# A change to a kernel

A Trainium2 kernel in raw Bass. Each change is traced through the code before it is run; then its result is given, and at the end why.

## The inputs

From the reference program:

~~~python
D_MODEL = 1024
BATCH = 1
SEQ = 512
DEPTH = 2
DEC_BATCH = 8
DEC_SEQ = 4
PAST_LEN = 2048
PAGE_SIZE = 128
N_HEADS = 8
N_KV_HEADS = 2
HEAD_DIM = D_MODEL // N_HEADS
KV_GROUP = N_HEADS // N_KV_HEADS
ROT_DIM = HEAD_DIM // 4
IDX_HEADS = 8
IDX_DIM = 64
IDX_ROT = IDX_DIM // 4
TOPK_MAX = 256
CONV_CH = D_MODEL
CONV_W = 3
D_FF = 4 * D_MODEL
N_META = 16
ROPE_THETA = 500000.0
QBLK = 128
LN_EPS = 1e-5
ALPHA = (2 * DEPTH) ** 0.25
BETA = (8 * DEPTH) ** -0.25
Q_W = N_HEADS * HEAD_DIM
KV_W = N_KV_HEADS * HEAD_DIM
IQ_W = IDX_HEADS * IDX_DIM
SPLITS = (Q_W, KV_W, KV_W, IQ_W, IDX_DIM, IDX_HEADS, CONV_CH, CONV_CH, CONV_CH, D_MODEL, D_MODEL)
P_TOTAL = Q_W + 2 * KV_W + IQ_W + IDX_DIM + IDX_HEADS + 3 * CONV_CH + 2 * D_MODEL
kernel_name = 'dsa_shortconv_gated_hybrid_step'
_drawn_inputs = setup_inputs
def setup_inputs(seed: int = 0) -> dict:
    key = jax.random.key(seed)
    ks = jax.random.split(key, 24)
    n_pages = PAST_LEN // PAGE_SIZE
    n_pool = (DEC_BATCH * n_pages * 5) // 4
    f32 = jnp.float32
    nrm = lambda k, s: jax.random.normal(k, s, f32)
    perm = jax.random.permutation(ks[0], n_pool)[:DEC_BATCH * n_pages]
    return {
        'x_prompt': nrm(ks[1], (BATCH, SEQ, D_MODEL)),
        'x_sample': nrm(ks[2], (DEC_BATCH, DEC_SEQ, D_MODEL)),
        'cache_k': nrm(ks[3], (DEPTH, n_pool, PAGE_SIZE, N_KV_HEADS, HEAD_DIM)),
        'cache_v': nrm(ks[4], (DEPTH, n_pool, PAGE_SIZE, N_KV_HEADS, HEAD_DIM)),
        'cache_idx_k': nrm(ks[5], (DEPTH, n_pool, PAGE_SIZE, IDX_DIM)),
        'state_conv': nrm(ks[6], (DEPTH, DEC_BATCH, CONV_W - 1, CONV_CH)),
        'page_table': perm.reshape(DEC_BATCH, n_pages).astype(jnp.int32),
        'meta_tokens': nrm(ks[7], (N_META, D_MODEL)),
        'w_in': nrm(ks[8], (DEPTH, D_MODEL, P_TOTAL)) * D_MODEL ** -0.5,
        'conv_w': nrm(ks[9], (DEPTH, CONV_W, CONV_CH)) * CONV_W ** -0.5,
        'w_attn_out': nrm(ks[10], (DEPTH, Q_W, D_MODEL)) * Q_W ** -0.5,
        'w_conv_out': nrm(ks[11], (DEPTH, CONV_CH, D_MODEL)) * CONV_CH ** -0.5,
        'w_o': nrm(ks[12], (DEPTH, D_MODEL, D_MODEL)) * (D_MODEL ** -0.5 * BETA),
        'ln1_g': 1.0 + 0.02 * nrm(ks[13], (DEPTH, D_MODEL)),
        'ln1_b': 0.02 * nrm(ks[14], (DEPTH, D_MODEL)),
        'w_up': nrm(ks[15], (DEPTH, D_MODEL, D_FF)) * D_MODEL ** -0.5,
        'w_down': nrm(ks[16], (DEPTH, D_FF, D_MODEL)) * (D_FF ** -0.5 * BETA),
        'ln2_g': 1.0 + 0.02 * nrm(ks[17], (DEPTH, D_MODEL)),
        'ln2_b': 0.02 * nrm(ks[18], (DEPTH, D_MODEL)),
    }
def setup_inputs(seed=0):
    import zlib
    import numpy as np
    out = dict(_drawn_inputs(seed))
    spreads = {}
    factors = {}
    for name, (base, spread) in spreads.items():
        noise = np.random.default_rng([zlib.crc32(name.encode()), seed]).standard_normal(out[name].shape)
        drawn = base * np.exp(spread * noise) if base else spread * noise
        out[name] = __import__('jax').numpy.asarray(drawn.astype(out[name].dtype))
    for name, factor in factors.items():
        out[name] = (out[name] * factor).astype(out[name].dtype)
    return out
~~~

## The kernel

This version passes the check below. Parts that the changes do not touch are left out, as marked.

~~~python
from contextlib import ExitStack, contextmanager
import concourse.bass as bass
from concourse import mybir
F32 = mybir.dt.float32
F32R = mybir.dt.float32r
BF16 = mybir.dt.bfloat16
I32 = mybir.dt.int32
U32 = mybir.dt.uint32
ACT = mybir.ActivationFunctionType
ALU = mybir.AluOpType
AX_X = mybir.AxisListType.X
P = 128
DM = 1024
KC = DM // P
DEPTH = 2
SEQ, N_META = 512, 16
RP = SEQ + N_META
NB, NS = 8, 4
RS = NB * NS
R = RP + RS
RH = R // 2
HEADS, KVH, HD = 8, 2, 128
# ... lines 23 to 27 left out
PAST, PAGE = 2048, 128
NPG = PAST // PAGE
TPP = PAST // P
KEYS_S = PAST + RS
# ... lines 32 to 34 left out
NG = DFF // DM
P_TOTAL = 7240
COL_Q, COL_K, COL_V, COL_QI, COL_KI = 0, 1024, 1280, 1536, 2048
# ... lines 38 to 48 left out
PTILES = TILES[:5]
# ... lines 50 to 56 left out
ORDER = (4, 0, 1, 2, 3)
# ... lines 58 to 67 left out
def apart(eng, started):
    eng.sem_inc(started, 1)
class Chain:
    def __init__(self, eng, sem, started):
        self.eng, self.sem, self.started, self.base, self.k = eng, sem, started, 0, 0
# ... lines 73 to 93 left out
def trunk_program(nc, a):
    with ExitStack() as ctx:
        def sb(name, shape, dt):
            return ctx.enter_context(nc.sbuf_tensor(name, shape, dt))
# ... lines 98 to 101 left out
        def at(name, shape, dt, off):
            return nc.alloc_sbuf_tensor_at(name, shape, dt, offset=off)
        BIG = KC * R * 4
        X = sb("X", [P, KC, R], F32)
        off_axh, off_axl, off_ahh, off_ahl = (arena(n, BIG) for n in ("r_axh", "r_axl", "r_ahh", "r_ahl"))
        AXh, AXl = at("AXh", [P, KC, R], F32R, off_axh), at("AXl", [P, KC, R], F32R, off_axl)
# ... lines 108 to 113 stand in the diff
        Q = at("Q", [P, KC, R], F32, off_q)
        SD = at("SD", [P, R], F32, off_q)
        RSTD = at("RSTD", [P, R], F32, off_q + 4 * R)
        XS, SS = at("XS", [P, R], F32, off_q + 8 * R), at("SS", [P, R], F32, off_q + 12 * R)
        off_sg = arena("r_sg", BIG)
        SG = at("SG", [P, KC, R], F32, off_sg)
# ... lines 120 to 138 left out
        KI, KD = at("KI", [P, R], F32, off_u + 8960), at("KD", [P, R], F32, off_u + 11200)
# ... lines 140 to 142 left out
        PP = [at(f"PP{i}", [P, RP], F32, off_u + 6688 + 2112 * i) for i in range(2)]
        PPT = [at(f"PPT{i}", [P, w], F32, off_u + 10912 + 2048 * i) for i, w in enumerate((512, 384))]
        MS = at("MS", [RS, KEYS_S], BF16, off_u)
# ... lines 146 to 148 left out
        NAT = [at(f"NAT{i}", [P, DM], F32, off_u + 4096 * i) for i in range(2)]
# ... lines 150 to 162 left out
        TKS = at("TKS", [RS, KEYS_S], F32, o)
        PS_S = at("PS_S", [P, KEYS_S], F32, off_m)
        O_S = at("O_S", [P, KV_W], F32, off_m + 8320)
        VT = at("VT", [P, KVH, R], F32, off_m)
        PALL = at("PALL", [P, P], F32, off_m + 1024)
        SCN = at("SCN", [P, P], F32, off_m + 2 * 4 * R)
        QIh = [at(f"QIh{c}", [P, RP], F32R, off_m + (8 * R + 4 * P + 4 * RP * c if c < 3 else 0)) for c in range(4)]
        SELF = at("SELF", [RS, 2, P], F32, off_m)
        SQ = at("SQ", [P, KC, RH], F32, off_m)
# ... lines 172 to 174 left out
        ident = sb("ident", [P, P], F32)
        identb = sb("identb", [P, P], BF16)
        caus = sb("caus", [P, P], F32)
        causb = sb("causb", [P, P], BF16)
        ones = sb("ones", [P, P], F32)
        selb = sb("selb", [RS, 2, P], BF16)
        expand = sb("expand", [P, P], F32)
        pick = sb("pick", [P, 2, RS], F32)
        newok = sb("newok", [RS, RS], F32)
# ... lines 184 to 187 left out
        WIB = sb("WIB", [P, 2, RS], F32)
# ... lines 189 to 192 left out
        top = sb("top", [P, 4, 8], F32)
        st = sb("st", [P, 16], F32)
        stp = sb("stp", [P, 2, 4], F32)
        eps, one = sb("eps", [P, 1], F32), sb("one", [P, 1], F32)
        PS = [ctx.enter_context(nc.psum_tensor(f"PS{s}", [P, 2, 512], F32)) for s in range(2)]
# ... lines 198 to 203 stand in the diff
        hi_done = [sem(f"hi_done{s}") for s in range(2)]
        lo_done = [sem(f"lo_done{s}") for s in range(2)]
        mm_done = [sem(f"mm_done{s}") for s in range(6)]
        half_mm, half_ea, half_ed, v1_ev = sem("half_mm"), sem("half_ea"), sem("half_ed"), sem("v1_ev")
        hid_ready = sem("hid_ready")
        evac_done = [sem(f"evac_done{s}") for s in range(2)]
# ... lines 210 to 217 stand in the diff
        qi_split = sem("qi_split")
        ki_t, ki_e, wi_mm, wib_ready = sem("ki_t"), sem("ki_e"), sem("wi_mm"), sem("wib_ready")
        kv_t, kv_e = sem("kv_t"), sem("kv_e")
        out_small = sem("out_small")
        out_k, out_v = [sem(f"out_k{i}") for i in range(2)], sem("out_v")
# ... lines 223 to 244 left out
        w_in_v = a["w_in"].rearrange("l (c p) n -> l p c n", p=P)
# ... lines 246 to 251 left out
        def rope_swap(half):
            return [(j + half) % (2 * half) if j < 2 * half else j for j in range(32)]
        @block.sync
        def _(sp):
            def load(s, n, src):
                sp.wait_ge(lo_done[s], n + 1)
# ... lines 258 to 269 stand in the diff
                for j, n in enumerate(("ln1_g", "ln1_b", "ln2_g", "ln2_b")):
                    sp.dma_start(PALL[56 * l + 8 * j:56 * l + 8 * j + 8, :],
# ... lines 272 to 285 stand in the diff
                load(0, use(0, 1), wcol(w_in_v, l, COL_QI + 2 * P))
                load(1, use(1, 1), wcol(w_in_v, l, COL_QI + 3 * P))
                load(0, use(0, 2), wcol(w_in_v, l, COL_KI))
                load(1, use(1, 2), wcol(w_in_v, l, COL_K))
                load(0, use(0, 3), wcol(w_in_v, l, COL_K + P))
                load(1, use(1, 3), wcol(w_in_v, l, COL_V))
                load(0, use(0, 4), wcol(w_in_v, l, COL_V + P))
                with sp.Fori(0, 4) as i:
                    for s in range(2):
                        load(s, l * USES[s] + (phase_use(s, QH) + i), wcol(w_in_v, l, COL_Q + s * P + i * (2 * P)))
                with sp.Fori(0, 4) as i:
                    for s in range(2):
                        load(s, l * USES[s] + (phase_use(s, GA) + i), wcol(w_in_v, l, COL_GA + s * P + i * (2 * P)))
                with sp.Fori(0, KC) as c:
                    for k, col in enumerate((COL_H, COL_CG, COL_BG, COL_GB)):
                        s, n = gate_use(k, c)
                        load(s, l * USES[s] + n, wcol(w_in_v, l, c * P + col))
                for name, ph in (("w_conv_out", CONV), ("w_attn_out", AO), ("w_o", WO)):
                    with sp.Fori(0, 4) as i:
                        for s in range(2):
                            load(s, l * USES[s] + (phase_use(s, ph) + i), wcol(w_views[name], l, s * P + i * (2 * P)))
                with sp.Fori(0, NG) as g:
                    with sp.Fori(0, 4) as i:
                        for s in range(2):
                            load(s, l * USES[s] + g * 8 + i + phase_use(s, MLP),
                                 wcol(w_views["w_up"], l, g * DM + i * (2 * P) + s * P))
                    with sp.Fori(0, 4) as i:
                        for s in range(2):
                            load(s, l * USES[s] + g * 8 + i + phase_use(s, MLP + 1),
                                 wcol(w_down_v, l * NG + g, i * (2 * P) + s * P))
                if l + 1 < DEPTH:
                    for s in range(2):
                        load(s, use(s, USES[s]), wcol(w_in_v, l + 1, COL_QI + P * s))
        @block.gpsimd
        def _(pool):
            def rest(s, n, slot):
                pool.wait_ge(hi_done[s], n + 1)
                pool.tensor_tensor(WL[slot][:, :, :], ST[s][:, :, :], WH[slot][:, :, :].bitcast(F32),
                                   ALU.subtract).then_inc(lo_done[s], 1)
# ... lines 325 to 330 left out
            for l in range(DEPTH):
                if l == 0:
                    pool.wait_ge(setup_t, 6)
# ... lines 334 to 343 left out
                pool.wait_ge(a_ready, l * READY + 16)
# ... lines 345 to 358 left out
                def gather(g, h, rows):
                    for b4 in range(4):
                        b = 4 * g + b4
                        pool.indirect_dma_start(KVB[h][b4][:].rearrange("p t d -> p (t d)"), None, rows,
# ... lines 363 to 390 left out
                def column_rests(ph, slots):
                    for t, slot in enumerate(slots):
# ... lines 393 to 400 left out
        def _(pe):
# ... lines 402 to 408 left out
            def unit(s, u, e, hi, lo, ready=None, slot=None, out=None, after=a_ready):
                slot, out = s if slot is None else slot, PS[s] if out is None else out
# ... lines 411 to 413 left out
                for k in range(KC):
                    if ready is not None:
                        pe.wait_ge(after, ready + k)
                    for x, y in ((WH[slot], hi), (WL[slot], hi), (WH[slot], lo)):
                        for h in range(2):
                            mm = pe.matmul(out[:, h, 0:RH], x[:, k, :], y[:, k, RH * h:RH * h + RH],
# ... lines 420 to 422 left out
            def half_unit(i, s, u, slot, ev, hi, lo, ready=None):
# ... lines 424 to 428 left out
                for k in range(KC):
                    if ready is not None:
                        pe.wait_ge(a_ready, ready + k)
                    mm = products(HALF[i % 4], slot, hi, lo, k, RH * h, RH * h + RH)
# ... lines 433 to 436 left out
            def half_mean(q):
                pe.wait_ge(xs_ready, q + 1)
                h = q % 2
                pe.matmul(PB[:, 2 * h, 0:RH], ones[:, :], XS[:, RH * h:RH * h + RH], start=True, stop=True
                          ).then_inc(ln_sum, 1)
            def half_var(q):
                pe.wait_ge(ln_red, q + 1)
# ... lines 444 to 460 stand in the diff
                    return l * USES[s] + n
                x0 = l * READY + 1
                def p1_half(i):
                    j = i % 6
                    ev = (half_ea, l * 24 + i - 3) if i > 3 else (half_ed, l * 24 + i - 3) if l > 0 else None
                    half_unit(i, j % 2, use(j % 2, j // 2), P1_SLOT[j], ev, AXh, AXl,
                              ready=x0 + KC * (i // 6) if j == 0 else None)
                for i in range(6):
                    p1_half(i)
                    if l > 0 and i == 0:
# ... lines 471 to 476 stand in the diff
                unit(0, use(0, 3), l * PAIR_USES, AXh, AXl, slot=2)
                pe.wait_ge(half_ea, l * 24 + 12)
                unit(1, use(1, 3), l * PAIR_USES, AXh, AXl, slot=4)
                unit(0, use(0, 4), None, AXh, AXl, slot=5, out=PB[:, 2:4, :])
                apart(pe, started)
                with pe.Fori(0, 4) as i:
                    for s in range(2):
                        unit(s, l * USES[s] + i + phase_use(s, QH), l * PAIR_USES + i + slot_use(QH), AXh, AXl)
                pe.wait_ge(ki_ready, l + 1)
                apart(pe, started)
                for t, (c0, n) in enumerate(TILES):
                    tr = pe.transpose(PB[0:n, 0, 80 * t:80 * t + 72], KI[0:72, c0:c0 + n], ident[0:72, 0:72])
                tr.then_inc(ki_t, 1)
                pe.matmul(PB[:, 1, 0:RS], expand[ID:ID + IH, :], KI[ID:ID + IH, RP:R], start=True, stop=True)
                pe.wait_ge(state_in, l * 16 + 16)
                pe.transpose(PB[:, 1, P:2 * P], SCN[:, :], ident[:, :]).then_inc(wi_mm, 1)
# ... lines 493 to 496 left out
                for t, (c0, n) in enumerate(TILES):
                    if t >= 2:
                        pe.wait_ge(kv_e, l * 6 + t - 1)
                    for h in range(KVH):
                        pe.transpose(PB[0:n, 2 + t % 2, P * h:P * h + P], KT[:, h, c0:c0 + n], ident[:, :])
                        tr = pe.transpose(PB[0:n, 2 + t % 2, 256 + P * h:256 + P * h + P], VT[:, h, c0:c0 + n],
                                          ident[:, :])
                    tr.then_inc(kv_t, 1)
# ... lines 505 to 508 left out
                for r in range(1, 5):
                    c0, n = PTILES[r]
                    for h in range(IH):
# ... lines 512 to 517 left out
                        hp = slice(ID * (h % 2), ID * (h % 2) + ID)
                        for k0 in range(0, KW[r], 512):
                            k1 = min(k0 + 512, KW[r])
                            for i, (x, y) in enumerate(((QIh[h // 2], KDh), (QIl[:, h // 2], KDh), (QIh[h // 2], KDl))):
                                mm = pe.matmul(PS[j % 2][0:n, k0 // 512, 0:k1 - k0], x[hp, c0:c0 + n], y[hp, k0:k1],
# ... lines 523 to 530 left out
                def ik_transposes(t):
# ... lines 532 to 534 left out
                    for i in range(4):
                        tok = 8 * jh + 2 * i
                        tr = pe.transpose(PB[:, j, P * i:P * i + P],
                                          IKB[g][:, j, tok:tok + 2, :].rearrange("p t d -> p (t d)"), ident[:, :])
                    tr.then_inc(kit_t, 1)
                for t in range(4):
                    ik_transposes(t)
                for q in range(4):
# ... lines 543 to 548 left out
                    for par in range(2):
                        for j in range(4):
                            mm = pe.matmul(PS[par][32 * j:32 * j + 32, jh, :],
# ... lines 552 to 564 left out
                for par in range(2):
                    for jh in range(2):
                        col = 512 * (2 * par + jh)
                        for g in range(2):
                            pe.matmul(PS[par][0:RS, jh, :], WIB[:, g, :], RELU_S[g][:, col:col + 512],
                                      start=(g == 0), stop=(g == 1))
                for g in range(2):
                    mm = pe.matmul(PB[0:RS, 1, 0:RS], WIB[:, g, :], RELU_S[g][:, PAST:KEYS_S],
# ... lines 573 to 576 left out
                with pe.Fori(0, 4) as i:
                    for s in range(2):
                        unit(s, l * USES[s] + i + phase_use(s, GA), l * PAIR_USES + i + slot_use(GA), AXh, AXl)
                pe.wait_ge(tks_ready, l + 1)
                pe.wait_ge(mp_ready, l + 1)
                for n in range(KVH):
                    apart(pe, started)
                    with pe.Fori(0, GRP) as i:
                        c = i + GRP * n
                        H = l * HEADS + c
                        def gate(k):
                            s, u = gate_use(k, c)
                            unit(s, l * USES[s] + u, l * PAIR_USES + gate_slot_use(k, c), AXh, AXl)
                        def p_logits(i):
                            r = ORDER[i]
                            c0, m = PTILES[r]
# ... lines 593 to 601 left out
                        def p_transposes(i):
# ... lines 603 to 608 left out
                            for kt in range(keys(r)):
                                k1 = min(P, KW[r] - P * kt)
                                tr = pe.transpose(PB[0:k1, 2, m * kt:m * kt + m], PP[i % 2][0:m, P * kt:P * kt + k1],
                                                  ident[0:m, 0:m])
                            tr.then_inc(pp_t, 1)
# ... lines 614 to 648 left out
                pe.transpose(PB[0:16, 0, P:2 * P], CSO[:, 16:18, :].rearrange("p r c -> p (r c)"),
                             ident[:, :]).then_inc(cso_t, 1)
# ... lines 651 to 662 left out
                for g in range(2):
                    def evacuated(t):
                        pe.wait_ge((kt_ea, kt_ed)[t % 2], l * 32 + 16 * g + t // 2 + 1)
                    def k_transposes(t):
# ... lines 667 to 672 left out
                        for j in range(4):
                            tr = pe.transpose(banks[t % 3][:, P * j:P * j + P],
                                              KVB[c // 2][b4][:, 4 * (c % 2) + j, HD * n:HD * n + HD], ident[:, :])
                        tr.then_inc(kt_t, 1)
# ... lines 677 to 705 left out
                    def pt_transposes(c):
# ... lines 707 to 710 left out
                        for j in range(w):
                            tr = pe.transpose(banks[c % 3][0:kn, P * j:P * j + P],
                                              PS_S[:, 512 * c + P * j:512 * c + P * j + kn], ident[:, :])
                        tr.then_inc(pt_t, 1)
                    for c in range(3):
                        pt_transposes(c)
                    for c in range(5):
# ... lines 718 to 720 left out
                        for j in range(w):
                            for b4 in range(4):
# ... lines 723 to 725 left out
                                vv = KVB[c // 2][b4][:, 4 * (c % 2) + j, :] if c < 4 else VN[0:RS, 5, :]
# ... lines 727 to 732 left out
                    for n in range(KVH):
                        tr = pe.transpose(PS[1][:, 1, P * n:P * n + P], O_S[:, HD * n:HD * n + HD], ident[:, :])
                    tr.then_inc(ot_t, 1)
                apart(pe, started)
                with pe.Fori(0, 4) as i:
                    for s in range(2):
                        unit(s, l * USES[s] + i + phase_use(s, AO), l * PAIR_USES + i + slot_use(AO), AXh, AXl,
# ... lines 740 to 746 left out
                def up_halves(i0, i1):
                    for i in range(i0, i1):
                        t = i % 6
                        half_unit(i, t % 2, use(t % 2, phase_use(t % 2, MLP) + t // 2), tail[t],
                                  (half_ea, l * 24 + 9 + i) if i > 3 else (half_ed, l * 24 + 9 + i), AXh, AXl,
# ... lines 752 to 768 left out
                for s in range(2):
                    pe.wait_ge(half_ea, l * 24 + 22 + 2 * s)
                    unit(s, use(s, phase_use(s, MLP) + 3), l * PAIR_USES + 34, AXh, AXl, slot=2 + s)
# ... lines 772 to 775 left out
                for g in range(NG - 1):
# ... lines 777 to 780 left out
                    with pe.Fori(0, 4) as i:
                        for s in range(2):
                            unit(s, l * USES[s] + i + phase_use(s, MLP + 2 + 2 * g), l * PAIR_USES + i + (39 + 8 * g), AXh, AXl)
# ... lines 784 to 795 left out
            for t, (c0, n) in enumerate([(16 + P * j, P) for j in range(4)] + [(RP, RS)]):
# ... lines 797 to 803 left out
                for c in range(KC):
                    tr = pe.transpose(PS[t % 2][0:n, c // 4, P * (c % 4):P * (c % 4) + P], X[:, c, c0:c0 + n], ident[:, :])
                tr.then_inc(y_t, 1)
        @block.scalar
        def _(act):
            def high(s, u, slot, w):
                act.wait_ge(loaded[s], u * 16 + 16)
                act.wait_ge(mm_done[slot], w + 1)
                act.copy(WH[slot][:, :, :], ST[s][:, :, :]).then_inc(hi_done[s], 1)
# ... lines 813 to 819 left out
            def p1_high(l, j):
                s, slot = j % 2, P1_SLOT[j]
                high(s, l * USES[s] + j // 2, slot, l * SLOT_USES[slot] + P1_SLOT_USE[j])
# ... lines 823 to 827 left out
            def ln_squares(q):
                h = q % 2
                for p in range(2):
                    act.wait_ge(ln_dev, 2 * q + p + 1)
                    act.activation(SQ[:, 4 * p:4 * p + 4, :], X[:, 4 * p:4 * p + 4, RH * h:RH * h + RH], ACT.Square
                                   ).then_inc(ln_sq, 1)
            def ln_root(q):
                h = q % 2
                act.wait_ge(ln_var, q + 1)
                act.activation(SD[:, RH * h:RH * h + RH], PB[:, 2 * h + 1, 0:RH], ACT.Sqrt, bias=eps[:, 0:1]).then_inc(ln_sd, 1)
            def ln_shift(q, c0, c1):
                h, j = q % 2, q // 2 % 2
                for c in range(c0, c1):
                    act.wait_ge(ln_norm, q * KC + c + 1)
# ... lines 842 to 861 stand in the diff
                    return l * USES[s] + n
                dsts = (QI[:, 0, :], QI[:, 1, :], QI[:, 2, :], QI[:, 3, :], KI[:, :], KT[:, 0, :])
                def p1_half(i):
                    half_done(l, 0, i, P1_SLOT[i % 6], 0)
                    h = i // 6
                    act.copy(dsts[i % 6][:, RH * h:RH * h + RH], HALF[i % 4]).then_inc(half_ea, 1)
# ... lines 868 to 883 left out
                p1_high(l, 6)
                p1_half(7)
                p1_half(8)
                p1_high(l, 7)
                p1_half(9)
                p1_high(l, 8)
# ... lines 890 to 894 left out
                for s, slot, dst in ((0, 2, KT[:, 1, :]), (1, 4, VT[:, 0, :])):
                    act.wait_ge(mm_done[slot], l * SLOT_USES[slot] + 3)
                    act.copy(halves(dst), PS[s][:, :, 0:RH]).then_inc(evac_done[s], 1)
                act.wait_ge(mm_done[5], l * SLOT_USES[5] + 3)
                act.copy(halves(VT[:, 1, :]), V1).then_inc(v1_ev, 1)
                apart(act, started)
                with act.Fori(0, 4) as i:
                    for s in range(2):
                        evac(s, l * USES[s] + i + phase_use(s, QH), l * SLOT_USES[s] + i + slot_use(QH),
                             lambda: act.copy(halves(Q[:, bass.ds(i * 2 + s, 1), :].rearrange("p o r -> p (o r)")),
                                              PS[s][:, :, 0:RH]))
                act.wait_ge(ki_t, l + 1)
                act.copy(WKN[:, 0:4, :], PB[:, 0, 0:320].rearrange("p (t d) -> p t d", t=4)[:, :, 0:72])
                act.copy(WKN[0:16, 4, :], PB[0:16, 0, 320:392])
                act.copy(WKN[0:RS, 5, :], PB[0:RS, 0, 400:472]).then_inc(ki_e, 1)
# ... lines 910 to 914 left out
                act.dma_start(a["o_iks"][l:l + 1].rearrange("o b s d -> (o b s) d"),
                              WKN[0:RS, 5, 0:ID]).then_inc(out_small, 16)
                for t, (c0, n) in enumerate(TILES):
# ... lines 918 to 920 left out
                    act.copy(KNS[t % 2][0:n, :], PB[0:n, 2 + t % 2, 0:256])
                    act.copy(VN[0:n, t, :], PB[0:n, 2 + t % 2, 256:512]).then_inc(kv_e, 1)
                    act.wait_ge(kv_e, l * 6 + t + 1)
                    apart(act, started)
                    if t < 5:
                        kd = a["o_k"][l:l + 1, 0, c0:c0 + n].rearrange("o r h d -> (o r) (h d)")
                        vd = a["o_v"][l:l + 1, 0, c0:c0 + n].rearrange("o r h d -> (o r) (h d)")
# ... lines 928 to 934 left out
                for r in range(1, 5):
                    n = PTILES[r][1]
                    for h in range(IH):
# ... lines 938 to 940 left out
                        act.activation(RELU_P[j % 2][0:n, 0:KW[r]],
                                       PS[j % 2][0:n].rearrange("p b k -> p (b k)")[:, 0:KW[r]],
                                       ACT.Relu).then_inc(sc_relu, 1)
                        j += 1
                def relu_group(g):
                    act.wait_ge(ss_step, l * 4 + 2 * g + 2)
                    for par in range(2):
                        e = act.activation(RELU_S[g][:, 1024 * par:1024 * par + 1024],
                                           PS[par][:, :, :].rearrange("p j t -> p (j t)"), ACT.Relu)
                    e.then_inc(ss_relu, 1)
                for t in range(16):
# ... lines 952 to 954 left out
                    act.copy(KIT[t % 4][:, :], PB[:, t % 4, :]).then_inc(kit_e, 1)
# ... lines 956 to 959 left out
                for g in range(2):
                    e = act.activation(RELU_S[g][:, PAST:KEYS_S], PB[:, 0, RS * g:RS * g + RS], ACT.Relu)
# ... lines 962 to 964 left out
                for par in range(2):
                    for jh in range(2):
                        e = act.copy(past[:, par, 4 * jh:4 * jh + 4, :],
                                     PS[par][0:RS, jh, :].rearrange("r (j p) -> r j p", j=4))
# ... lines 969 to 974 left out
                def minus_exp(s, u, w, dst, c):
                    evac(s, u, w, lambda: act.activation(halves(dst[:, bass.ds(c, 1), :].rearrange("p o r -> p (o r)")),
                                                         PS[s][:, :, 0:RH], ACT.Exp, scale=-1.0))
# ... lines 978 to 987 left out
                act.copy(QST[:, :], Q[:, 0, 0:RP]).then_inc(qst_done, 1)
                apart(act, started)
                with act.Fori(0, KC) as c:
# ... lines 991 to 1020 left out
                    def p_out(i):
                        c0, m = PTILES[ORDER[i]]
# ... lines 1023 to 1041 left out
                    act.copy(QST[:, :], Q[:, bass.ds((c + 1) % KC, 1), 0:RP].rearrange("p o r -> p (o r)")).then_inc(qst_done, 1)
# ... lines 1043 to 1050 left out
                act.copy(CSN[0:16, 1, :], PB[0:16, 0, P:2 * P]).then_inc(cso_e, 1)
# ... lines 1052 to 1062 left out
                for g in range(2):
                    for t in range(0, 32, 2):
# ... lines 1065 to 1067 left out
                        act.copy(KTR[t % 4][:, :], banks[t % 3]).then_inc(kt_ea, 1)
                    act.wait_ge(ls_max, l * 2 + g + 1)
                    for c in (4, 0, 1, 2, 3):
                        src, w = (PB[:, c, :], 512) if c < 4 else (PS[1][:, 1, 0:RS], RS)
                        act.activation(PS_S[:, 512 * c:512 * c + w], src, ACT.Exp, bias=st[:, 5:6], scale=SC_HD,
                                       accum_out=st[:, 6 + c:7 + c]).then_inc(ls_exp, 1)
                    act.wait_ge(ot_t, l * 2 + g + 1)
                    for n in range(KVH):
                        col = RP + NS * 4 * g
                        e = act.copy(Q[:, GRP * n:GRP * n + GRP, col:col + 4 * NS].rearrange("p h (b s) -> p b h s", s=NS),
                                     PS[1][:, 1, P * n:P * n + P].rearrange("p (b h s) -> p b h s", b=4, s=NS)
# ... lines 1079 to 1088 left out
                act.wait_ge(a_ready, l * READY + 40)
# ... lines 1090 to 1101 left out
                def up_half(i):
# ... lines 1103 to 1105 left out
                    h = slice(RH * (i // 6), RH * (i // 6) + RH)
# ... lines 1107 to 1128 left out
                def up_full(s, e, mm, slot, t, done):
                    act.wait_ge(mm_done[slot], mm)
                    act.wait_ge(hid_ready, done)
                    act.activation(halves(MT[s][:, :]), PS[s][:, :, 0:RH], ACT.Relu).then_inc(evac_done[s], 1)
# ... lines 1133 to 1152 left out
                def next_high(j):
                    if l + 1 < DEPTH:
                        p1_high(l + 1, j)
# ... lines 1156 to 1171 left out
            for t, (c0, n) in enumerate([(16 + P * j, P) for j in range(4)] + [(RP, RS)]):
# ... lines 1173 to 1175 left out
                act.copy(NAT[t % 2][0:n, :], PS[t % 2][0:n].rearrange("p b k -> p (b k)")).then_inc(y_e, 1)
                act.wait_ge(y_e, t + 1)
                dst = a["o_y"][0, P * t:P * t + P, :] if t < 4 else a["o_ys"].rearrange("b s d -> (b s) d")
                act.dma_start(dst, NAT[t % 2][0:n, :]).then_inc(out_y[t % 2], 16)
# ... lines 1180 to 1183 left out
        def apart_drain(eng):
            apart(eng, started)
            return eng.drain()
        @block.vector
        def _(dve):
            own = Chain(dve, dve_own, started)
            for s in range(2):
                dve.sem_inc(evac_done[s], 1)
            for q in (lp_exp, pp_t, op_mm, op_e):
                dve.sem_inc(q, 2)
# ... lines 1194 to 1200 stand in the diff
                return e
            own.link(dve.tensor_scalar(IDX[:, :], PTB[:, :], float(PAGE // TPP), SEG[:, 0:1], ALU.mult, ALU.add))
# ... lines 1203 to 1209 stand in the diff
            def chunk(t, c):
# ... lines 1211 to 1220 stand in the diff
                for p in range(2):
                    x = X[:, 4 * p:4 * p + 4, RH * h:RH * h + RH]
                    dve.tensor_tensor(x, x, PB[:, 2 * h, 0:RH].unsqueeze(1).to_broadcast([P, 4, RH]), ALU.subtract
                                      ).then_inc(ln_dev, 1)
            def ln_squares_sum(q):
# ... lines 1226 to 1229 left out
                dve.tensor_tensor(SS[:, RH * h:RH * h + RH], SQ[:, 0, :], SQ[:, 1, :], ALU.add).then_inc(ln_red, 1)
            def ln_inverse(q):
                rows = slice(RH * (q % 2), RH * (q % 2) + RH)
                dve.wait_ge(ln_sd, q + 1)
                own.link(dve.reciprocal(RSTD[:, rows], SD[:, rows]))
            def ln_scale(q, c0, c1, lows=True):
                h, j = q % 2, q // 2 % 2
                rows = slice(RH * h, RH * h + RH)
                for c in range(c0, c1 + 2 * (c1 == KC)):
                    if c < KC:
                        dve.scalar_tensor_tensor(X[:, c, rows], X[:, c, rows], PL[:, 16 * j + c:16 * j + c + 1], RSTD[:, rows],
                                                 ALU.mult, ALU.mult).then_inc(ln_norm, 1)
                    if c > 1 and lows:
                        dve.wait_ge(ln_aff, q * KC + c - 1)
                        dve.tensor_tensor(AXl[:, c - 2, rows], X[:, c - 2, rows], AXh[:, c - 2, rows].bitcast(F32),
                                          ALU.subtract).then_inc(a_ready, 1)
            for l in range(DEPTH):
# ... lines 1247 to 1281 left out
                apart_drain(dve).then_inc(kv_ready, 1)
                def in_parts(hi, lo, v):
                    own.link(dve.tensor_copy(hi, v))
                    return dve.tensor_tensor(lo, v, hi.bitcast(F32), ALU.subtract)
# ... lines 1286 to 1293 left out
                apart_drain(dve).then_inc(q_ready, 1)
# ... lines 1295 to 1302 left out
                for g in range(2):
                    e = dve.scalar_tensor_tensor(WIB[:, g, :], PB[:, 1, 0:RS], SC_WI, pick[:, g, :], ALU.mult, ALU.mult)
                e.then_inc(wib_ready, 1)
                j = 0
                for r in range(1, 5):
                    c0, n = PTILES[r]
# ... lines 1309 to 1321 left out
                for r in range(1, 5):
                    n = PTILES[r][1]
                    e = dve.scalar_tensor_tensor(TK[r][0:n, P * r:P * r + n], caus[0:n, 0:n], NEG_KEY,
# ... lines 1325 to 1440 left out
                apart_drain(dve).then_inc(cso_ready, 1)
# ... lines 1442 to 1451 left out
                with own.fori(4, 4) as i:
                    s_top()
                    s_take()
                    for s in range(2):
# ... lines 1456 to 1458 left out
                        dve.tensor_tensor(bb, PS[s][:, :, 0:RH], bb, ALU.mult).then_inc(evac_done[s], 1)
# ... lines 1460 to 1509 left out
                dve.tensor_tensor(AXl[:, :, RP:R], Q[:, :, RP:R], AXh[:, :, RP:R].bitcast(F32), ALU.subtract
                                  ).then_inc(a_ready, KC)
# ... lines 1512 to 1519 left out
                def xs_add(t, rows, last=None):
# ... lines 1521 to 1524 left out
                    else:
                        dve.tensor_tensor(XS[:, rows], XS[:, rows], X[:, t, rows], ALU.add).then_inc(xs_ready, 1)
# ... lines 1527 to 1531 left out
                def column_pair(e, w, scale):
                    for s in range(2):
                        dve.wait_ge(mm_done[s], l * SLOT_USES[s] + w + 2)
                        residual(halves(X[:, s, :]), PS[s][:, :, 0:RH], scale).then_inc(evac_done[s], 1)
                        dve.wait_ge(evac_done[s], l * PAIR_USES + e + 2)
                        xs_add(s, both)
                def column_half(group, i, scale, ws):
# ... lines 1539 to 1543 left out
                    t, rows = 2 + i % 6, slice(RH * (i // 6), RH * (i // 6) + RH)
                    residual(X[:, t, rows], HALF[i % 4], scale).then_inc(half_ed, 1)
# ... lines 1546 to 1562 left out
                def hidden(n, h, hh, hl):
                    dve.wait_ge(relu_h, l * 38 + n + 1)
                    own.link(dve.tensor_tensor(h, h, h, ALU.mult))
                    dve.tensor_tensor(hl, h, hh.bitcast(F32), ALU.subtract).then_inc(hid_ready, 1)
                def up_half(i):
                    rows = slice(RH * (i // 6), RH * (i // 6) + RH)
# ... lines 1569 to 1583 left out
                for g in range(NG - 1):
                    with own.fori(4, 0) as i:
                        for s in range(2):
# ... lines 1587 to 1589 left out
                            residual(x, PS[s][:, :, 0:RH], ALPHA if g == 0 else None).then_inc(evac_done[s], 1)
# ... lines 1591 to 1600 left out
def constants():
# ... lines 1602 to 1616 left out
    pick = np.zeros((P, 2, RS), f)
# ... lines 1618 to 1623 left out
    expand = np.zeros((P, P), f)
# ... lines 1625 to 1655 left out
~~~

## The check

Each version is built for the chip and then run in the instruction-level simulator with its race detector on. The run must end, and the outputs must be finite and agree with the reference within bounds. A version can fail by a data race, a semaphore race, a deadlock, NaN or inf, wrong values, a read of memory that it has not written, or a refusal by the build. The simulator fills memory that was never written with NaN and refuses most reads of bytes that still belong to an earlier tile. The race detector takes semaphore waits and drains, with what follows from them, as order. Queue order serves between TensorE's matmuls and transposes, except in the row-tile case below; on another engine it does not order a compute instruction's write after an earlier compute instruction's read, whatever the distance. It also counts as data races, when nothing orders them, two engines on one PSUM bank and 32-partition quadrant, reads included; two matmuls from different row tiles of one tiling mode into one bank and quadrant; and two Pool instructions in which different Q7 cores both read or both write the same 16 partitions, the cores being counted from each operand's start partition. A wait on an engine's compute instruction covers its earlier compute instructions. Most reads of SBUF or PSUM bytes last written under another tensor's name are refused, padding included.

## Change 1, to the kernel above

~~~diff
--- before.py
+++ after.py
@@ -108,6 +108,7 @@
         AHh, AHl = at("AHh", [P, KC, R], F32R, off_ahh), at("AHl", [P, KC, R], F32R, off_ahl)
         KVB = [[at(f"KVB{h}{b4}", [P, TPP // 2, KV_W], F32, (off_axh, off_axl, off_ahh, off_ahl)[2 * h + b4 // 2]
                    + b4 % 2 * (TPP // 2 * KV_W * 4)) for b4 in range(4)] for h in range(2)]
+        XIN = [at(f"XIN{t}", [P, DM], F32, off_ahh + 4096 * t) for t in range(6)]
         IKB = [at(f"IKB{g}", [P, 4, TPP, ID], F32, o) for g, o in enumerate((off_ahh, off_ahl))]
         RELU_S = [at(f"RELU_S{g}", [P, KEYS_S], F32, o) for g, o in enumerate((off_ahh, off_ahl))]
         off_q = arena("r_q", BIG)
@@ -198,6 +199,11 @@
         PB = ctx.enter_context(nc.psum_tensor("PB", [P, 4, 512], F32))
         HALF = [PS[i // 2][:, i % 2, 0:RH] for i in range(4)]
         V1 = PB[:, 2:4, 0:RH]
+        XT = [(0, 16)] + [(16 + P * j, P) for j in range(4)] + [(RP, RS)]
+        def x_banks(t):
+            return PS[t % 2] if t < 4 else PB[:, 2 * (t - 4):2 * (t - 4) + 2, :]
+        def x_rows(t, hb):
+            return x_banks(t)[:, hb, :].rearrange("p (c r) -> p c r", r=P)[:, :, 0:XT[t][1]]
         def sem(name):
             return ctx.enter_context(nc.semaphore(name))
         loaded = [sem(f"loaded{s}") for s in range(2)]
@@ -210,8 +216,8 @@
         started = sem("started")
         a_ready = sem("a_ready")
         dve_own = sem("dve_own")
-        const_in, x_in = sem("const_in"), [sem(f"x_in{i}") for i in range(2)]
-        setup_t, setup_e = sem("setup_t"), sem("setup_e")
+        const_in, id_in, x_in = sem("const_in"), sem("id_in"), [sem(f"x_in{t}") for t in range(6)]
+        setup_t, setup_e, setup_h, setup_l = sem("setup_t"), sem("setup_e"), sem("setup_h"), sem("setup_l")
         params_t = sem("params_t")
         idx_ready, tables_in, state_in, ik_in = sem("idx_ready"), sem("tables_in"), sem("state_in"), sem("ik_in")
         ki_ready, kv_ready, q_ready = sem("ki_ready"), sem("kv_ready"), sem("q_ready")
@@ -258,12 +264,14 @@
                 sp.dma_start(ST[s][:, :, :], src).then_inc(loaded[s], 16)
             def wcol(v, l, col):
                 return v[bass.ds(l, 1), :, :, bass.ds(col, P)].rearrange("o p c n -> (o p) c n")
+            for s in range(2):
+                load(s, 0, w_in_v[0, :, :, COL_QI + P * s:COL_QI + P * s + P])
             with nc.allow_non_contiguous_dma(reason="page ids, one word each"):
                 for j in range(NPG):
                     sp.dma_start(PTB[8 * j:8 * j + 8, :],
                                  a["page_table"][:, j:j + 1].rearrange("b j -> j b").to_broadcast([8, NB])
                                  ).then_inc(const_in, 16)
-            for t, n in ((ident, "c_ident"), (caus, "c_caus"), (expand, "c_expand"), (pick, "c_pick"),
+            for t, n in ((caus, "c_caus"), (expand, "c_expand"), (pick, "c_pick"),
                          (newok, "c_newok"), (SEG, "c_seg"), (SELF, "c_sel")):
                 sp.dma_start(t[:], a[n]).then_inc(const_in, 16)
             for l in range(DEPTH):
@@ -272,14 +280,6 @@
                                  a[n][l].rearrange("(c d) -> c d", d=P)).then_inc(const_in, 16)
                 sp.dma_start(PALL[56 * l + 32:56 * l + 56, :],
                              a["conv_w"][l].rearrange("j (c d) -> (j c) d", d=P)).then_inc(const_in, 16)
-            for s in range(2):
-                load(s, 0, w_in_v[0, :, :, COL_QI + P * s:COL_QI + P * s + P])
-            srcs = [(a["meta_tokens"], 16)] + [(a["x_prompt"][0, P * t:P * t + P, :], P) for t in range(4)]
-            srcs += [(a["x_sample"].rearrange("b s d -> (b s) d"), RS)]
-            for t, (src, n) in enumerate(srcs):
-                if t >= 2:
-                    sp.wait_ge(setup_t, t - 1)
-                sp.dma_start(NAT[t % 2][0:n, :], src).then_inc(x_in[t % 2], 16)
             for l in range(DEPTH):
                 def use(s, n):
                     return l * USES[s] + n
@@ -444,17 +444,17 @@
                 h = q % 2
                 pe.matmul(PB[:, 2 * h + 1, 0:RH], ones[:, :], SS[:, RH * h:RH * h + RH], start=True, stop=True
                           ).then_inc(ln_var, 1)
-            pe.wait_ge(const_in, 16 * (NPG + 7 + 10))
-            for t, (c0, n) in enumerate([(0, 16)] + [(16 + P * j, P) for j in range(4)] + [(RP, RS)]):
-                pe.wait_ge(x_in[t % 2], 16 * (t // 2 + 1))
-                if t >= 2:
+            pe.wait_ge(id_in, 16)
+            for t, (c0, n) in enumerate(XT):
+                pe.wait_ge(x_in[t], 16)
+                if 2 <= t < 4:
                     pe.wait_ge(setup_e, t - 1)
+                    pe.wait_ge(setup_l, t - 1)
                 for c in range(KC):
-                    tr = pe.transpose(PS[t % 2][:, c // 4, P * (c % 4):P * (c % 4) + n],
-                                      NAT[t % 2][0:n, P * c:P * c + P], ident[0:n, 0:n])
+                    tr = pe.transpose(x_banks(t)[:, c // 4, P * (c % 4):P * (c % 4) + n],
+                                      XIN[t][0:n, P * c:P * c + P], ident[0:n, 0:n])
                 tr.then_inc(setup_t, 1)
-            pe.transpose(PB[:, 0, 0:112], PALL[0:112, :], ident[0:112, 0:112]).then_inc(params_t, 1)
-            pe.wait_ge(setup_e, 6)
+            pe.wait_ge(setup_e, 4)
             apart(pe, started)
             for l in range(DEPTH):
                 def use(s, n):
@@ -471,6 +471,11 @@
                         half_mean(4 * l - 1)
                     if l > 0 and i == 2:
                         half_var(4 * l - 1)
+                if l == 0:
+                    pe.wait_ge(const_in, 16 * (NPG + 6 + 10))
+                    pe.wait_ge(setup_e, 6)
+                    pe.wait_ge(setup_l, 6)
+                    pe.transpose(PB[:, 0, 0:112], PALL[0:112, :], ident[0:112, 0:112]).then_inc(params_t, 1)
                 for i in range(6, 12):
                     p1_half(i)
                 pe.wait_ge(half_ea, l * 24 + 10)
@@ -842,20 +847,28 @@
                     x, b = X[:, c, RH * h:RH * h + RH], PL[:, 16 * j + 8 + c:16 * j + 9 + c]
                     act.activation(AXh[:, c, RH * h:RH * h + RH], x, ACT.Identity, bias=b)
                     act.activation(x, x, ACT.Identity, bias=b).then_inc(ln_aff, 1)
-            for j in range(2):
+            act.dma_start(ident[:, :], a["c_ident"]).then_inc(id_in, 16)
+            srcs = [(a["meta_tokens"], 16)] + [(a["x_prompt"][0, P * t:P * t + P, :], P) for t in range(4)]
+            srcs += [(a["x_sample"].rearrange("b s d -> (b s) d"), RS)]
+            for t, (src, n) in enumerate(srcs):
+                act.dma_start(XIN[t][0:n, :], src).then_inc(x_in[t], 16)
+            for t, (c0, n) in enumerate(XT):
+                if t == 2:
+                    for j in range(2):
+                        p1_high(0, j)
+                act.wait_ge(setup_t, t + 1)
+                for hb in range(2):
+                    e = act.copy(AXh[:, 4 * hb:4 * hb + 4, c0:c0 + n], x_rows(t, hb))
+                e.then_inc(setup_h, 1)
+                for hb in range(2):
+                    e = act.copy(X[:, 4 * hb:4 * hb + 4, c0:c0 + n], x_rows(t, hb))
+                e.then_inc(setup_e, 1)
+            for j in range(2, 6):
                 p1_high(0, j)
-            act.wait_ge(const_in, 16 * (NPG + 7 + 10))
+            act.wait_ge(const_in, 16 * (NPG + 6 + 10))
             act.copy(identb[:, :], ident[:, :])
             act.mul(causb[:, :], caus[:, :], NEG_MASK)
             act.copy(selb[:, :, :], SELF[:, :, :])
-            for t, (c0, n) in enumerate([(0, 16)] + [(16 + P * j, P) for j in range(4)] + [(RP, RS)]):
-                act.wait_ge(setup_t, t + 1)
-                for hb in range(2):
-                    e = act.copy(X[:, 4 * hb:4 * hb + 4, c0:c0 + n],
-                                 PS[t % 2][:, hb, :].rearrange("p (c r) -> p c r", r=P)[:, :, 0:n])
-                e.then_inc(setup_e, 1)
-            for j in range(2, 6):
-                p1_high(0, j)
             apart(act, started)
             for l in range(DEPTH):
                 def use(s, n):
@@ -1194,7 +1207,17 @@
             dve.memset(ones[:, :], 1.0 / DM)
             dve.memset(eps[:, :], EPS)
             dve.memset(one[:, :], 1.0)
-            dve.wait_ge(const_in, 16 * (NPG + 7 + 10))
+            for t, (c0, n) in enumerate(XT):
+                dve.wait_ge(setup_h, t + 1)
+                apart(dve, started)
+                for hb in range(2):
+                    e = dve.tensor_tensor(AXl[:, 4 * hb:4 * hb + 4, c0:c0 + n], x_rows(t, hb),
+                                          AXh[:, 4 * hb:4 * hb + 4, c0:c0 + n].bitcast(F32), ALU.subtract)
+                e.then_inc(setup_l, 1)
+                if t in (3, 5):
+                    dve.wait_ge(setup_l, t + 1)
+                    apart_drain(dve).then_inc(a_ready, KC)
+            dve.wait_ge(const_in, 16 * (NPG + 6 + 10))
             def half_rows():
                 for h in range(2):
                     e = dve.tensor_scalar(IDXH[:, h, :], IDX[:, :], 2.0, float(h), ALU.mult, ALU.add)
@@ -1203,7 +1226,6 @@
             half_rows().then_inc(idx_ready, 1)
             dve.wait_ge(params_t, 1)
             own.link(dve.tensor_copy(PTT[:, :], PB[:, 0, 0:112]))
-            dve.wait_ge(setup_e, 6)
             def split(hi, lo, src):
                 own.link(dve.tensor_copy(hi, src))
                 dve.tensor_tensor(lo, src, hi.bitcast(F32), ALU.subtract).then_inc(a_ready, 1)
@@ -1211,10 +1233,6 @@
                 return t[:, bass.ds(c, 1), :].rearrange("p o r -> p (o r)")
             def halves(v):
                 return v.rearrange("p (h r) -> p h r", h=2)
-            for h in range(2):
-                rows = slice(RH * h, RH * h + RH)
-                for c in range(KC):
-                    split(AXh[:, c, rows], AXl[:, c, rows], X[:, c, rows])
             def ln_center(q):
                 h = q % 2
                 dve.wait_ge(ln_sum, q + 1)
~~~

### Trace

1. The diff in order, by hunk.
 - `XIN[0..5]`, six `[P, DM]` F32 tiles at `off_ahh + 4096*t`.
 - `XT`, `x_banks`, `x_rows`: t = 0..3 use `PS[t % 2]`, t = 4 uses PB banks 0-1, t = 5 uses PB banks 2-3.
 - Semaphores `id_in`, six `x_in`, `setup_h`, `setup_l`.
 - SP: the two weight loads go first; `c_ident` and the input loads leave SP.
 - PE: waits on `id_in` and `x_in[t]`, transposes `XIN`; the PALL transpose moves behind `p1_half(5)`.
 - ACT: issues the ident and XIN DMAs, then copies each tile into `AXh` and `X`.
 - DVE: computes `AXl` straight from PSUM, increments `a_ready` twice; the old split loop goes.

2. Space and names of `XIN`. The arena `BIG` is 8*560*4 = 17920 bytes, and six tiles take 24576, so XIN[4] (16384 to 20480) crosses from `r_ahh` into what follows. The `arena` body is left out; if `r_ahl` is adjacent, the span ends at 6656 bytes into it. The rows read are `XIN[t][0:n, ...]`, and the DMA writes exactly `XIN[t][0:n, :]` under the same name. For t = 0, n = 16 on both sides. Nothing unwritten is read there.

3. Counts on `const_in`. SP issues 16 page loads, then caus, expand, pick, newok, SEG, SELF, which is 6, then 2*(4+1) = 10. The waits ask for `16 * (NPG + 6 + 10)`, the full 32 increments. ident has its own `id_in` with `pe.wait_ge(id_in, 16)`. ACT's `act.copy(identb[:, :], ident[:, :])` follows its wait on `setup_t`, which PE increments only after `id_in`, so ident is ordered for ACT too.

4. PE reuse of the PSUM tiles. t = 0 writes PS[0], t = 1 PS[1]; t = 2 waits `setup_e >= 1` and `setup_l >= 1`, so both readers of PS[0] have finished tile 0; t = 3 waits for 2 of each. t = 4 and 5 write PB banks not used before in this phase. PE against its readers is closed by those waits.

5. `a_ready`. After t = 3, DVE has finished columns 0 to 400; half 0 needs 0 to 280. `dve.wait_ge(setup_l, t + 1)` and the drain precede the +8. After t = 5 the second +8 gives 16. PE asks `x0 + KC * (i // 6)` plus k: 1..8 for i = 0, and 9..16 for i = 6. AXh is covered because DVE waited on `setup_h`. The first matmul into `HALF[0]`, which lies in PS[0], follows `a_ready >= 1`, hence `setup_l` 4, and `setup_e` 4. Level.

6. Could the moved PALL transpose deadlock? It sits behind `p1_half(0..5)`, where i = 4 and 5 wait `half_ea` 1 and 2. ACT reaches those evacuations after `p1_high(0, 2..5)` and `const_in`, none of which needs `params_t`. The DVE wait on `params_t` comes after both `a_ready` increments. `setup_e` 6 and `setup_l` 6 also come without `params_t`. No cycle appears in the printed lines.

7. Operand legality of the subtract: `dve.tensor_tensor(AXl..., x_rows(t, hb), AXh...bitcast(F32), ALU.subtract)`. One input is PSUM and the other SBUF; the Trainium skill's PSUM page allows VectorE at most one PSUM tensor input, so the form holds. Shapes are [P, 4, n] on all three. The bytes of AXh were written by ACT and awaited.

8. Who touches one PSUM bank when DVE starts? ACT per tile runs in this order:
 `e = act.copy(AXh[...], x_rows(t, hb))` for hb = 0, 1, then `e.then_inc(setup_h, 1)`, then
 `e = act.copy(X[:, 4 * hb:4 * hb + 4, c0:c0 + n], x_rows(t, hb))` for hb = 0, 1, then `e.then_inc(setup_e, 1)`.
 DVE runs `dve.wait_ge(setup_h, t + 1)`, `apart(dve, started)`, then reads `x_rows(t, hb)` for hb = 0, 1.
 At t = 0, `setup_h` becomes 1 when the second AXh copy ends. From there ACT is free to read PS[0] bank 0, then bank 1, for `X`, while DVE reads the same banks for `AXl`. All 128 partitions are read by both, so every quadrant is shared.

9. Does anything order the pair? DVE waits for `setup_h`, which stands before the X copies; it does not wait for `setup_e` here. ACT does not wait for `setup_l` between the copies; its next wait is `setup_t >= t + 2`. `apart` is only `eng.sem_inc(started, 1)` on the DVE queue, an increment and no wait. `apart_drain` empties DVE after the reads. At t = 3 PS[1] is shared in the same way; at t = 5 it is PB banks 2 and 3. The pair is open in all six trips.

10. Does read against read count? The Trainium skill's PSUM page states that two engines on one bank and quadrant at once raise `PSUM_COLLISION`, ScalarE reads with VectorE reads included, and that colliding readers can get wrong data. The check counts the same pair, reads included.

11. A possible closing through PE: tile t + 2 waits for `setup_e` and `setup_l`, which orders PE after both readers, not one reader against the other. The removed DVE line `dve.wait_ge(setup_e, 6)` belonged to a version in which DVE split `X` in SBUF, so only ACT evacuated these transpose banks.

12. Weighing. Space, counts, names and the wait graph hold as far as printed. The ACT copy into X and the DVE subtract into AXl meet on the same bank and quadrants with no semaphore between them, from the first tile on. The forecast is a data race reported as a PSUM bank conflict in setup, before any value is compared.

Verdict before the run: it fails with a data race (chance of passing: 4 in 100).

### Result

The version failed with a data race.

~~~text
PsumBankConflict: PSUM bank conflict (core 0): DVE READ(PS0) and the earlier Activation READ(PS0) both use PSUM bank 0, partitions 0-31, and nothing orders them: the earlier instruction is Activation instruction #10 and engine DVE is only synchronized with Activation instructions through #9.
Prior Instruction I-10653 : ACT TensorCopy out=[dt.float32@X_set:[[4480, 128], [560, 4], [1, 16]]] in=[dt.float32@PS0_set:[[1024, 128], [128, 4], [1, 16]]] 
Current Instruction I-13205 : DVE TensorTensor out=[dt.float32r@AXl_50_set:[[4480, 128], [560, 4], [1, 16]]] in=[dt.float32@PS0_set:[[1024, 128], [128, 4], [1, 16]], dt.float32@AXh_49_set:[[4480, 128], [560, 4], [1, 16]]] op=AluOpType.subtract 
~~~

## Trying a fix

Steps 8 and 9 found it: Activation #10 is tile 0's first `X` copy, while `setup_h` orders DVE only through #9, the second `AXh` copy. Both read PS0 bank 0. DVE must wait for `setup_e`, which covers all four copies of each tile.

~~~diff
--- before.py
+++ after.py
@@ -1209,5 +1209,5 @@
             dve.memset(one[:, :], 1.0)
             for t, (c0, n) in enumerate(XT):
-                dve.wait_ge(setup_h, t + 1)
+                dve.wait_ge(setup_e, t + 1)
                 apart(dve, started)
                 for hb in range(2):
~~~

`setup_e` reaches t + 1 with the last X copy of tile t, so both `AXh` copies and both `X` copies precede the subtract. ACT's next tile lies in other banks, and PE rewrites a PS pair only after `setup_l`. ACT never waits for `setup_l`, so no cycle arises. `setup_h` is then counted but not awaited, which is harmless. The remaining risk is in left-out parts: the arena layout under `XIN` and the Pool lines that reuse it. Chance of passing: 85 in 100.

The patched version passed the check.

The run confirms the one-line patch; the patched version was not run on a chip. It cures the fault: DVE's read of each tile now follows ACT's last read of it. The price is the overlap of each subtract with the `X` copies of the same tile. DVE still subtracts straight from PSUM. The reason given before the run for the absence of a cycle was too short: at tiles 2 and 3 ACT does depend on `setup_l`, because it waits for `setup_t` and PE waits for `setup_l` 1 and 2. These counts need only tiles 0 and 1, whose copies stand earlier in ACT's queue, so no cycle arises. `setup_h` is still incremented but no longer awaited, so it could be removed. The printed setup loop shows no second place.

## Why change 1 failed

The rule that decides the case is that two engines may not use one PSUM bank and 32-partition quadrant at once, reads included. It comes from the check, and the Trainium skill's PSUM page states it for the chip. A run on a chip would be harmed when the two reads overlap. Before the change ACT alone read the input transposes out of PSUM; DVE split `X` in SBUF, after `setup_e` reached 6.

The trace in hindsight. The forecast was right, and by the right cause: steps 8 and 9 decided it, down to tile 0 and bank 0.

A false detail, step 9: ACT's "next wait is `setup_t >= t + 2`". After t = 1, `p1_high(0, 0)` comes first, with waits on `loaded` and `mm_done`; after t = 5, where no `setup_t` wait follows in this loop, come the later `p1_high` calls. The X copies precede these, so the finding stands. Step 11 is too wide: by `if 2 <= t < 4` only tiles 2 and 3 wait for `setup_e` and `setup_l`, while tiles 4 and 5 go to PB banks without that wait; its conclusion that PE does not order the two readers holds.

Step 2 rested on left-out `arena` lines. The patched version keeps the XIN tiles, the `const_in` counts, the two `a_ready` increments and the moved PALL transpose, so its pass bears out the conclusions of steps 2, 3, 5 and 6 as far as the check goes.

To carry over. When a second engine is given its own read of a PSUM tile that another engine evacuates, check that every access of that bank and quadrant by the first engine is ordered before or after the new read, not only the copy whose result it needs.
